# A change to a kernel

A Trainium2 kernel in Tile for eight cores. Each change is traced through the code before it is run; then its result is given, and at the end why.

## The inputs

From the reference program:

~~~python
D_MODEL = 1024
BATCH = 1
SEQ = 1024
DEPTH = 1
MIX_WIDTH = D_MODEL
SGU_GROUPS = 4
SGU_CH = D_MODEL // 8
SGU_WIDTH = SGU_GROUPS * SGU_CH
CHUNK = 128
DIFF_HEADS = 4
DIFF_QK_DIM = D_MODEL // 16
DIFF_V_DIM = 2 * DIFF_QK_DIM
DIFF_QK_WIDTH = DIFF_HEADS * 2 * DIFF_QK_DIM
DIFF_WIDTH = DIFF_HEADS * DIFF_V_DIM
Q_BLOCK = 128
IN_WIDTH = 2 * SGU_WIDTH + 2 * DIFF_QK_WIDTH + DIFF_WIDTH
MEM_LEN = 256
MEM_HEADS = 4
MEM_HEAD_DIM = D_MODEL // MEM_HEADS
MEM_WIDTH = MEM_HEADS * MEM_HEAD_DIM
N_GROUPS = 4
EXPERTS_PER_GROUP = 8
N_EXPERTS = N_GROUPS * EXPERTS_PER_GROUP
TOP_K = 2
D_EXPERT = D_MODEL // 2
EXPERT_BLOCK = 128
RMS_EPS = 1e-6
LN_EPS = 1e-5
kernel_name = "hymba_sgu_diffattn_alibi_memxattn_hmoe"
~~~

The reference program's inputs, by name, type and shape, before any split over the cores:

~~~text
x: bfloat16 [1, 1024, 1024]
mem: bfloat16 [1, 256, 1024]
norm_mix: bfloat16 [1, 1024]
w_in: bfloat16 [1, 1024, 2560]
sgu_ln_g: bfloat16 [1, 4, 128]
sgu_ln_b: bfloat16 [1, 4, 128]
sgu_w: bfloat16 [1, 4, 128, 128]
sgu_b: bfloat16 [1, 4, 128]
lambda_q1: bfloat16 [1, 64]
lambda_k1: bfloat16 [1, 64]
lambda_q2: bfloat16 [1, 64]
lambda_k2: bfloat16 [1, 64]
diff_subln: bfloat16 [1, 128]
w_out: bfloat16 [1, 1024, 1024]
norm_xq: bfloat16 [1, 1024]
norm_mem: bfloat16 [1, 1024]
w_q_mem: bfloat16 [1, 1024, 1024]
w_kv_mem: bfloat16 [1, 1024, 2048]
w_o_mem: bfloat16 [1, 1024, 1024]
norm_ffn: bfloat16 [1, 1024]
w_router_group: bfloat16 [1, 1024, 4]
b_router_group: bfloat16 [1, 4]
w_router_expert: bfloat16 [1, 1024, 32]
b_router_expert: bfloat16 [1, 32]
w_gate: bfloat16 [1, 32, 1024, 512]
w_up: bfloat16 [1, 32, 1024, 512]
w_down: bfloat16 [1, 32, 512, 1024]
norm_final: bfloat16 [1024]
~~~

## The kernel

This version passes the check below. Parts that the changes do not touch are left out, as marked.

~~~python
import numpy as np
import concourse.bass as bass
import concourse.tile as tile
from concourse import mybir
from contextlib import ExitStack
from concourse.replica_groups import get_cc_xor_peer_info
F32 = mybir.dt.float32
BF = mybir.dt.bfloat16
F16 = mybir.dt.float16
I32 = mybir.dt.int32
ACT = mybir.ActivationFunctionType
ALU = mybir.AluOpType
AX = mybir.AxisListType
ENG = mybir.EngineType
G8 = [list(range(8))]
C = 24
C0 = 16
C1 = C - C0
A2A = "R p S f -> S p R f"
def input_shard_spec():
    a = ("core_a", "core_b", "hbm")
    return {"x": (None, a, None)}
def kernel(tc, ins, outs):
    with tc.manual_schedule(engines={ENG.PE, ENG.Activation, ENG.DVE, ENG.Pool, ENG.SP}):
        body(tc, ins, outs)
def body(tc, ins, outs):
    nc = tc.nc
    pid_sp = nc.sync.partition_id()
    pid_pl = nc.gpsimd.partition_id()
    with ExitStack() as es:
        cst = es.enter_context(tc.sbuf_pool(name="cst", bufs=1))
        wts = es.enter_context(tc.sbuf_pool(name="wts", bufs=1))
        act = es.enter_context(tc.sbuf_pool(name="act", bufs=1))
        psp = es.enter_context(tc.psum_pool(name="ps", bufs=1))
        esA = ExitStack()
        pA = esA.enter_context(tc.sbuf_pool(name="pA", bufs=1))
        def k4(shape, dt, name):
            return pA.tile(shape, dt, tag="k4", bufs=4, name=name)
        def ps(shape=(128, 512), dt=F32):
            return psp.tile(list(shape), dt, tag="ps", bufs=8, name="pst")
        def small(shape, dt=F32, name="sm"):
            return act.tile(list(shape), dt, name=name)
        def load(dst, src, after=None, **kw):
            d = nc.sync.dma_start(out=dst, in_=src, **kw)
            if after is not None:
                tc.add_manual_dep(d.ins, after.ins.name,
                                  mybir.DependencyInfo(mybir.DependencyClass.Sync, mybir.DependencyReason.DATA), reason="pace")
            return d
        dummy = cst.tile([128, 1], F32, name="dummy")
        def mark():
            return nc.gpsimd.memset(dummy[:], 0.0)
        def bigw(name):
            return wts.tile([128, 8, 1024], BF, tag="bigw", bufs=4, name=name)
        def w8(name, shape):
            return wts.tile(shape, BF, tag="w8", bufs=3, name=name)
        x = pA.tile([128, 1024], BF, name="x")
        load(x[:], ins["x"][0])
        gmx = cst.tile([8, 128], BF, name="gmx")
        load(gmx[:], ins["norm_mix"][0].rearrange("(k p) -> k p", p=128))
        w_in = ins["w_in"][0].rearrange("(k p) n -> p k n", p=128)
        w_qk = bigw("w_qk")
        gl = cst.tile([29, 128], BF, name="gl")
        sgw = wts.tile([128, 4, 128], BF, name="sgw")
        lng = pA.tile([128, 512], BF, name="lng")
        lnb = pA.tile([128, 512], BF, name="lnb")
        lamv = pA.tile([128, 4, 64], BF, name="lamv")
        load(w_qk[:, 0:2], w_in[:, 0:2, 1024:2048])
        load(w_qk[:, 2:4], w_in[:, 2:4, 1024:2048])
        for i, k in enumerate(("norm_mem", "norm_xq", "norm_ffn")):
            load(gl[8 * i:8 * i + 8], ins[k][0].rearrange("(k p) -> k p", p=128))
        load(w_qk[:, 4:6], w_in[:, 4:6, 1024:2048])
        load(w_qk[:, 6:8], w_in[:, 6:8, 1024:2048])
        w_v = w8("w_v", [128, 8, 512])
        load(w_v[:], w_in[:, :, 2048:2560])
        load(gl[24:25], ins["diff_subln"][0:1])
        load(gl[25:29], ins["sgu_b"][0])
        for i, k in enumerate(("lambda_q1", "lambda_k1", "lambda_q2", "lambda_k2")):
            load(lamv[:, i], ins[k][0].partition_broadcast(128))
        w_uv = bigw("w_uv")
        mem = k4([128, 2, 1024], BF, "mem")
        load(mem[:], ins["mem"][0].rearrange("(m p) d -> p m d", p=128))
        w_kv = wts.tile([128, 8, 256], BF, name="w_kv")
        wkv_d = ins["w_kv_mem"][0].rearrange("(k p) n -> p k n", p=128)
        load(w_kv[:, :, 0:128], wkv_d[:, :, bass.ds(pid_sp * 128, 128)])
        load(w_kv[:, :, 128:256], wkv_d[:, :, bass.ds(pid_sp * 128 + 1024, 128)])
        load(sgw[:], ins["sgu_w"][0].rearrange("g t s -> t g s"))
        load(lng[:], ins["sgu_ln_g"][0].rearrange("g c -> (g c)").partition_broadcast(128))
        load(lnb[:], ins["sgu_ln_b"][0].rearrange("g c -> (g c)").partition_broadcast(128))
        load(w_uv[:, 0:4], w_in[:, 0:4, 0:1024])
        load(w_uv[:, 4:8], w_in[:, 4:8, 0:1024])
        tab = np.zeros((8, 4), np.float32)
        for c in range(8):
            tab[c, 0] = 2.0 ** (-2.0 * (c // 2 + 1))
        tabd = nc.inline_tensor(tab, name="core_table")
        pc = cst.tile([128, 4], F32, name="pc")
        nc.gpsimd.dma_start(out=pc[:], in_=tabd[bass.ds(pid_pl, 1), :].rearrange("a b -> (a b)").partition_broadcast(128))
        idf = cst.tile([128, 128], F32, name="idf")
        nc.gpsimd.memset(idf[:], 1.0)
        nc.gpsimd.affine_select(out=idf[:], in_=idf[:], compare_op=ALU.is_equal, fill=0.0, base=0,
                                pattern=[[-1, 128]], channel_multiplier=1)
        mhalf = cst.tile([128, 4], F32, name="mhalf")
        nc.gpsimd.memset(mhalf[:], -0.5)
        idb = cst.tile([128, 128], BF, name="idb")
        nc.vector.tensor_copy(idb[:], idf[:])
        idh = cst.tile([128, 128], F16, name="idh")
        nc.vector.tensor_copy(idh[:], idf[:])
        def powm(out, in_, eps, more=None):
            n = out.free_size() if callable(out.free_size) else out.free_size
            if more is None:
                nc.gpsimd.tensor_scalar(out=out, in0=in_, scalar1=eps, scalar2=None, op0=ALU.add)
            else:
                nc.gpsimd.tensor_scalar(out=out, in0=in_, scalar1=more, scalar2=eps, op0=ALU.add, op1=ALU.add)
            nc.gpsimd.tensor_tensor(out=out, in0=out, in1=mhalf[:, 0:n], op=ALU.pow)
        wz = cst.tile([128, 128], BF, name="wz")
        nc.gpsimd.memset(wz[:], 0.0)
        def warm(n, w=128):
            p = ps()
            for _ in range(n):
                nc.tensor.matmul(p[:, :w], wz[:, 0:128], wz[:, :w], start=True, stop=True)
        junk = act.tile([128, 1024], BF, name="junk")
        def sq(src, n, ms):
            nc.scalar.activation(junk[:, :src.shape[-1]], src, ACT.Square, scale=float(n) ** -0.5, accum_out=ms)
        def mm(out, pairs, start=True, stop=True, chk=False):
            n = len(pairs)
            for i, (l, r) in enumerate(pairs):
                nc.tensor.matmul(out, l, r, start=(start and i == 0), stop=(stop and i == n - 1), skip_group_check=chk)
        def split(hi, lo, src):
            nc.scalar.copy(hi, src)
            nc.vector.tensor_tensor(out=lo, in0=src, in1=hi, op=ALU.subtract)
        def gsplit(hi, lo, src, g):
            nc.scalar.activation(hi, src, ACT.Copy, scale=g)
            nc.vector.scalar_tensor_tensor(out=lo, in0=src, scalar=g, in1=hi, op0=ALU.mult, op1=ALU.subtract)
        def banked(out, make, g, mid=None):
            pp = [ps() for _ in range(4)]
            sl = [pp[k % 4][:, 128 * (k // 4):128 * (k // 4) + 128] for k in range(8)]
            for q in range(2):
                for k in range(4 * q, 4 * q + 4):
                    make(k, sl[k])
                if q and mid:
                    mid()
                for k in range(4 * q, 4 * q + 4):
                    gsplit(out[0][:, k], out[1][:, k], sl[k], g[:, k:k + 1])
        def hilo(name):
            return (act.tile([128, 8, 128], BF, tag="hlh", bufs=2, name=name + "h"),
                    act.tile([128, 8, 128], BF, tag="hll", bufs=2, name=name + "l"))
        def diag(r, name):
            dh = pA.tile([128, 128], BF, tag="dh", bufs=3, name=name + "h")
            dl = pA.tile([128, 128], BF, tag="dl", bufs=3, name=name + "l")
            nc.vector.tensor_scalar(out=dh[:], in0=idf[:], scalar1=r, scalar2=None, op0=ALU.mult)
            nc.vector.scalar_tensor_tensor(out=dl[:], in0=idf[:], scalar=r, in1=dh[:], op0=ALU.mult, op1=ALU.subtract)
            return dh[:], dl[:]
        warm(34)
        pg = ps((128, 1024), BF)
        nc.tensor.transpose(pg[:, 0:8], gmx[:], idb[0:8, 0:8])
        gTm = cst.tile([128, 8], F32, name="gTm")
        nc.vector.tensor_copy(gTm[:], pg[:, 0:8])
        ms = small([128, 1], name="msx")
        ms_b = small([128, 1], name="msx_b")
        nc.vector.tensor_tensor_reduce(out=junk[:, 512:1024], in0=x[:, 512:1024], in1=x[:, 512:1024], scale=1.0 / 1024, scalar=0.0,
                                       op0=ALU.mult, op1=ALU.add, accum_out=ms_b[:])
        sq(x[:, 0:512], 1024, ms[:])
        powm(ms[:], ms[:], 1e-6, ms_b[:])
        dg = diag(ms[:], "dgx")
        hT = hilo("hT")
        banked(hT, lambda k, p: mm(p, [(x[:, 128 * k:128 * k + 128], d) for d in dg]), gTm)
        mm_ = small([128, 2], name="msm")
        for m in range(2):
            sq(mem[:, m], 1024, mm_[:, m:m + 1])
        ioi = k4([128, 1024], I32, "ioi")
        nc.gpsimd.iota(ioi[:], pattern=[[1, 1024]], base=-896, channel_multiplier=-1)
        bias = pA.tile([128, 1024], F32, name="bias")
        nc.vector.tensor_copy(bias[:], ioi[:])
        nc.vector.tensor_scalar(out=bias[:], in0=bias[:], scalar1=pc[:, 0:1], scalar2=None, op0=ALU.mult)
        nc.gpsimd.affine_select(out=bias[:, 896:1024], in_=bias[:, 896:1024], compare_op=ALU.is_ge, fill=-1e30,
                                base=0, pattern=[[-1, 128]], channel_multiplier=1)
        tri = cst.tile([128, 128], BF, name="tri")
        nc.gpsimd.memset(tri[:], 1.0)
        nc.gpsimd.affine_select(out=tri[:], in_=tri[:], compare_op=ALU.is_gt, fill=0.0, base=0,
                                pattern=[[1, 128]], channel_multiplier=-1)
        onesb = cst.tile([128, 128], BF, name="onesb")
        nc.gpsimd.memset(onesb[:], 1.0)
        ioc_i = cst.tile([128, C], I32, name="ioc_i")
        nc.gpsimd.iota(ioc_i[:], pattern=[[1, C]], base=1, channel_multiplier=0)
        ioc = cst.tile([128, C], F32, name="ioc")
        nc.gpsimd.tensor_copy(ioc[:], ioc_i[:])
        powm(mm_[:], mm_[:], 1e-6)
        dgm = [diag(mm_[:, m:m + 1], "dgm%d" % m) for m in range(2)]
        pq, pk = ps(), ps()
        for k in range(8):
            for t in range(2):
                for b, (p, off) in enumerate(((pq, 0), (pk, 512))):
                    for h in range(4):
                        nc.tensor.matmul(p[:, 128 * h:128 * h + 128], w_qk[:, k, off + 128 * h:off + 128 * h + 128], hT[t][:, k],
                                         start=(k == 0 and t == 0 and h == 0), stop=(k == 7 and t == 1 and h == 3),
                                         skip_group_check=True)
        pg = ps((128, 1024), BF)
        nc.tensor.transpose(pg[:, 0:29], gl[:], idb[0:29, 0:29])
        gT = cst.tile([128, 29], F32, name="gT")
        nc.vector.tensor_copy(gT[:], pg[:, 0:29])
        g_mem, g_xq, g_ffn = gT[:, 0:8], gT[:, 8:16], gT[:, 16:24]
        sgbT = gT[:, 25:29]
        gsub = cst.tile([128, 1], F32, name="gsub")
        nc.vector.tensor_scalar(out=gsub[:], in0=gT[:, 24:25], scalar1=0.8, scalar2=None, op0=ALU.mult)
        qk = [pA.tile([64, 8, 128], BF, tag="qk", bufs=4, name="qk%d" % i) for i in range(4)]
        for s in range(2):
            for b, p in ((0, pq), (2, pk)):
                src = p[64 * s:64 * s + 64].rearrange("p (h t) -> p h t", h=4)
                hi, lo = qk[b][:, s::2], qk[b + 1][:, s::2]
                sc = 0.125 if b == 0 else 1.0
                nc.scalar.activation(hi, src, ACT.Copy, scale=sc)
                nc.vector.scalar_tensor_tensor(out=lo, in0=src, scalar=sc, in1=hi, op0=ALU.mult, op1=ALU.subtract)
        Q = pA.tile([128, 8, 128], BF, name="Q")
        K = pA.tile([128, 8, 128], BF, name="K")
        KL = pA.tile([64, 8, 128], BF, name="KL")
        V = pA.tile([128, 8, 2, 128], BF, name="V")
        KV = pA.tile([128, 8, 4, 256], BF, name="KV")
        with tc.collective(replica_groups=G8, shared_outs=[Q[:], K[:], KL[:], V[:], KV[:]], sems=3) as cc:
            s_qk, s_v, s_kv = cc.sems
            qh, ql, kh, kl = qk
            for o, i in ((Q[0:64], qh), (K[0:64], kh), (K[64:128], kh), (Q[64:128], ql), (KL[:], kl)):
                cc.remote_dma_broadcast_einops(o, i[:], remote_sem=s_qk, rearrange=A2A)
            cc.wait_inc(s_qk, 80, acquire=[Q[:], K[:], KL[:]])
            vd = pA.tile([128, 8, 2, 128], BF, tag="vo", name="vd")
            p = ps()
            mm(p[:], [(hT[i][:, k], w_v[:, k]) for k in range(8) for i in range(2)])
            pv = p[:].rearrange("p (h d) -> p h d", h=4)
            nc.scalar.copy(vd[:, 0::2, 0], pv)
            nc.vector.tensor_tensor(out=vd[:, 0::2, 1], in0=pv, in1=vd[:, 0::2, 0], op=ALU.subtract)
            nc.vector.tensor_copy(vd[:, 1::2], vd[:, 0::2])
            cc.remote_dma_broadcast_einops(V[:].rearrange("p r a d -> p r (a d)"), vd[:].rearrange("p r a d -> p r (a d)"),
                                           remote_sem=s_v, rearrange=A2A)
            cc.wait_inc(s_v, 16, acquire=[V[:]])
            m_v = mark()
            w_out = bigw("w_out")
            wo_d = ins["w_out"][0].rearrange("(k p) n -> p k n", p=128)
            load(w_out[:, 0:4], wo_d[:, 0:4], after=m_v)
            load(w_out[:, 4:8], wo_d[:, 4:8])
            w_q = bigw("w_q")
            wq_d = ins["w_q_mem"][0].rearrange("(k p) n -> p k n", p=128)
            load(w_q[:, 0:4], wq_d[:, 0:4])
            load(w_q[:, 4:8], wq_d[:, 4:8])
            mnh = pA.tile([128, 8, 256], BF, tag="mo", bufs=2, name="mnh")
            mnl = pA.tile([128, 8, 256], BF, tag="mo", bufs=2, name="mnl")
            gv = pA.tile([128, 4, 128], F32, name="gv")
            uu = pA.tile([128, 512], F32, name="uu")
            def gate(n):
                p = ps()
                mm(p[:], [(hT[i][:, k], w_uv[:, k, 512 - 512 * n:1024 - 512 * n]) for k in range(8) for i in range(2)])
                nc.scalar.activation((gv[:].rearrange("p g c -> p (g c)"), uu[:])[n], p[:], ACT.Gelu)
            osend = [None]
            st = {}
            def S(i):
                nk = (i + 1) * 128
                sb = k4([128, 1024], F32, "sb")
                mxs = small([128, 2], name="mxs%d" % i)
                nch = (nk + 511) // 512
                for c in range(nch):
                    w = min(512, nk - 512 * c)
                    kb = slice(4 * c, 4 * c + w // 128)
                    p = ps()
                    mm(p[:, :w], [(Q[:, i], K[:, kb]), (Q[0:64, i], KL[:, kb])])
                    nc.vector.tensor_tensor_reduce(out=sb[:, 512 * c:512 * c + w], in0=p[:, :w],
                                                   in1=bias[:, 1024 - nk + 512 * c:1024 - nk + 512 * c + w],
                                                   scale=1.0, scalar=-3e38, op0=ALU.add, op1=ALU.max, accum_out=mxs[:, c:c + 1])
                nmx = small([128, 1], name="nmx%d" % i)
                nc.vector.tensor_reduce(out=nmx[:], in_=mxs[:, :nch], axis=AX.X, op=ALU.max, negate=True)
                pr = pA.tile([128, 1024], F16, tag="pr", bufs=3, name="pr")
                sm = small([128, 1], name="smx%d" % i)
                nc.scalar.activation(pr[:, :nk], sb[:, :nk], ACT.Exp, bias=nmx[:], accum_out=sm[:])
                st[i] = [pr, sm]
            def T(i):
                pr, sm = st[i]
                nk = (i + 1) * 128
                pT = ps((128, 1024), F16)
                for b in range(i + 1):
                    nc.tensor.transpose(pT[:, 128 * b:128 * b + 128], pr[:, 128 * b:128 * b + 128], idh[:])
                pts = pA.tile([128, 1024], F16, tag="pts", bufs=2, name="pts")
                nc.vector.tensor_copy(pts[:, :nk], pT[:, :nk])
                co = small([128, 1], name="co%d" % i)
                nc.vector.reciprocal(co[:], sm[:])
                st[i] = [pts, co]
            def P(i):
                pts, co = st[i]
                if i == 7:
                    osend[0] = pA.tile([128, 8, 128], F32, tag="mo", bufs=2, name="osend")
                po = ps((128, 128))
                mm(po[:], [(pts[:, 128 * b:128 * b + 128], V[:, b, a]) for b in range(i + 1) for a in range(2)])
                nc.scalar.activation(osend[0][:, i], po[:], ACT.Copy, scale=co[:])
            def mem_norm(dgs):
                for q in range(2):
                    pp = ps(), ps()
                    for j in range(4):
                        k = 4 * q + j
                        for m in range(2):
                            o = 256 * (j // 2) + 128 * m
                            mm(pp[j % 2][:, o:o + 128], [(mem[:, m, 128 * k:128 * k + 128], d) for d in dgs[m]])
                    for j in range(4):
                        k = 4 * q + j
                        o = 256 * (j // 2)
                        gsplit(mnh[:, k], mnl[:, k], pp[j % 2][:, o:o + 256], g_mem[:, k:k + 1])
            kvs = pA.tile([128, 4, 256], BF, name="kvs")
            def mem_k():
                p = ps()
                mm(p[:, :256], [(w_kv[:, k, 0:128], t[:, k]) for k in range(8) for t in (mnh, mnl)])
                split(kvs[:, 0], kvs[:, 1], p[:, :256])
            def mem_v():
                p = ps()
                for m in range(2):
                    sl = slice(128 * m, 128 * m + 128)
                    mm(p[:, sl], [(t[:, k, sl], w_kv[:, k, 128:256]) for k in range(8) for t in (mnh, mnl)])
                split(kvs[:, 2], kvs[:, 3], p[:, :256])
            wsT = pA.tile([128, 4, 128], BF, name="wsT")
            vnh = pA.tile([128, 512], BF, tag="qk", bufs=4, name="vnh")
            vnl = pA.tile([128, 512], BF, tag="qk", bufs=4, name="vnl")
            ao = uu
            vnf = gv[:].rearrange("p g c -> p (g c)")
            def sgu_w():
                pw = ps((128, 1024), BF)
                for g in range(4):
                    nc.tensor.transpose(pw[:, 128 * g:128 * g + 128], sgw[:, g], idb[:])
                nc.scalar.copy(wsT[:].rearrange("p g t -> p (g t)"), pw[:, :512])
                nc.gpsimd.affine_select(out=wsT[:], in_=wsT[:], compare_op=ALU.is_ge, fill=0.0, base=0,
                                        pattern=[[0, 4], [1, 128]], channel_multiplier=-1)
            mv = small([128, 4, 2], name="mv")
            lr = small([128, 4], name="lr")
            def sgu_stats():
                st6 = small([128, 4, 6], name="st6")
                for g in range(4):
                    nc.vector.bn_stats(out=st6[:, g], in_=gv[:, g])
                    nc.vector.bn_aggr(out=mv[:, g], in_=st6[:, g])
                nc.gpsimd.tensor_copy(lr[:], mv[:, :, 1])
                powm(lr[:], lr[:], 1e-5)
            def sgu_ln():
                for g in range(4):
                    nc.vector.tensor_scalar(out=gv[:, g], in0=gv[:, g], scalar1=mv[:, g, 0:1], scalar2=lr[:, g:g + 1],
                                            op0=ALU.subtract, op1=ALU.mult)
                nc.gpsimd.tensor_tensor(out=vnf, in0=vnf, in1=lng[:], op=ALU.mult)
                nc.gpsimd.tensor_tensor(out=vnf, in0=vnf, in1=lnb[:], op=ALU.add)
            def sgu_mm():
                split(vnh[:], vnl[:], vnf)
                p = ps()
                for g in range(4):
                    sl = slice(128 * g, 128 * g + 128)
                    mm(p[:, sl], [(wsT[:, g], vnh[:, sl]), (wsT[:, g], vnl[:, sl])])
                for g in range(4):
                    sl = slice(128 * g, 128 * g + 128)
                    nc.vector.scalar_tensor_tensor(out=ao[:, sl], in0=p[:, sl], scalar=sgbT[:, g:g + 1], in1=uu[:, sl],
                                                   op0=ALU.add, op1=ALU.mult)
            cT = hilo("cT")
            def a_T():
                p = ps()
                for j in range(4):
                    nc.tensor.transpose(p[:, 128 * j:128 * j + 128], ao[:, 128 * j:128 * j + 128], idf[:])
                split(cT[0][:, 0:4], cT[1][:, 0:4], p[:].rearrange("p (j t) -> p j t", j=4))
            mem_norm(dgm)
            gate(0)
            sgu_w()
            sgu_stats()
            gate(1)
            sgu_ln()
            lp = small([128, 2, 64], name="lp")
            nc.vector.tensor_tensor(out=lp[:], in0=lamv[:, 0::2], in1=lamv[:, 1::2], op=ALU.mult)
            ld = small([128, 2], name="ld")
            nc.vector.tensor_reduce(out=ld[:], in_=lp[:], axis=AX.X, op=ALU.add)
            le = small([128, 2], name="le")
            nc.scalar.activation(le[:], ld[:], ACT.Exp)
            lam = small([128, 1], name="lam")
            nc.vector.tensor_tensor(out=lam[:], in0=le[:, 0:1], in1=le[:, 1:2], op=ALU.subtract)
            nc.vector.tensor_scalar(out=lam[:], in0=lam[:], scalar1=0.2, scalar2=-1.0, op0=ALU.add, op1=ALU.mult)
            S(7)
            S(6)
            mem_k()
            S(5)
            mem_v()
            cc.remote_dma_broadcast_einops(KV[:].rearrange("p r a d -> p r (a d)"), kvs[:].rearrange("p a d -> p (a d)"),
                                           remote_sem=s_kv, repeat="R p f -> S p R f")
            cc.wait_inc(s_kv, 16, acquire=[KV[:]])
            m_kv = mark()
            T(7)
            sgu_mm()
        S(4)
        P(7)
        T(6)
        S(3)
        P(6)
        a_T()
        T(5)
        S(2)
        P(5)
        T(4)
        S(1)
        P(4)
        T(3)
        S(0)
        P(3)
        T(2)
        T(1)
        P(2)
        T(0)
        P(1)
        P(0)
        w_o = bigw("w_o")
        wom_d = ins["w_o_mem"][0].rearrange("(k p) n -> p k n", p=128)
        load(w_o[:, 0:4], wom_d[:, 0:4], after=m_kv)
        load(w_o[:, 4:8], wom_d[:, 4:8])
        orecv = pA.tile([128, 8, 128], F32, tag="vo", name="orecv")
# ... lines 407 to 411 left out
        brt = cst.tile([128, 36], BF, name="brt")
        load(brt[:, 0:4], ins["b_router_group"][0].partition_broadcast(128), after=m_o)
        load(brt[:, 4:36], ins["b_router_expert"][0].partition_broadcast(128))
        w_r = wts.tile([128, 8, 36], BF, name="w_r")
        load(w_r[:, :, 0:4], ins["w_router_group"][0].rearrange("(k p) n -> p k n", p=128))
        load(w_r[:, :, 4:36], ins["w_router_expert"][0].rearrange("(k p) n -> p k n", p=128))
        wg_d = ins["w_gate"][0].rearrange("e (k p) f -> e p k f", p=128)
        wu_d = ins["w_up"][0].rearrange("e (k p) f -> e p k f", p=128)
        wd_d = ins["w_down"][0].rearrange("e (k p) f -> e p k f", p=128)
        WE = {}
        def load_expert(e, parts="gud"):
            if "g" in parts:
                WE[e] = [bigw("wgu"), None]
            if "d" in parts:
                WE[e][1] = w8("wd", [128, 4, 1024])
            for c, d in (("g", wg_d), ("u", wu_d), ("d", wd_d)):
                if c in parts:
                    t = {"g": WE[e][0][:, :, 0:512], "u": WE[e][0][:, :, 512:1024], "d": WE[e][1] and WE[e][1][:]}[c]
                    load(t, d[bass.ds(pid_sp + 8 * e, 1)].rearrange("o p k f -> p (o k) f"))
        load_expert(0)
        px = ps(), ps()
        for n in range(2):
            sl = slice(512 * n, 512 * n + 512)
            mm(px[n][:], [(cT[i][:, k], w_out[:, k, sl]) for k in range(4) for i in range(2)], stop=False)
        warm(32)
        oo = k4([128, 4, 128], F32, "oo")
        oms = small([128, 4], name="oms")
        for h in range(2):
            nc.vector.scalar_tensor_tensor(out=oo[:, 2 * h:2 * h + 2], in0=orecv[:, 4 * h + 1:4 * h + 4:2], scalar=lam[:],
                                           in1=orecv[:, 4 * h:4 * h + 4:2], op0=ALU.mult, op1=ALU.add)
        for g in range(4):
            sq(oo[:, g], 128, oms[:, g:g + 1])
        powm(oms[:], oms[:], 1e-6)
        for g in range(4):
            if g % 2:
                nc.scalar.activation(oo[:, g], oo[:, g], ACT.Copy, scale=oms[:, g:g + 1])
            else:
                nc.vector.tensor_scalar(out=oo[:, g], in0=oo[:, g], scalar1=oms[:, g:g + 1], scalar2=None, op0=ALU.mult)
        pp = ps(), ps()
        for g in range(4):
            nc.tensor.transpose(pp[g // 2][:, 128 * (g % 2):128 * (g % 2) + 128], oo[:, g], idf[:])
        for h in range(2):
            sl = slice(4 + 2 * h, 6 + 2 * h)
            gsplit(cT[0][:, sl], cT[1][:, sl], pp[h][:, 0:256].rearrange("p (j t) -> p j t", j=2), gsub[:])
        def residual(px, lhs, w, ks, res, name, gcols, tT, pool_work=None):
            o = act.tile([128, 1024], F32, tag="big", bufs=2, name=name)
            ms2 = small([128, 2], name="ms_" + name)
            for n in range(2):
                sl = slice(512 * n, 512 * n + 512)
                mm(px[n][:], [(lhs[i][:, k], w[:, k, sl]) for k in ks for i in range(2)], start=False)
                nc.vector.tensor_tensor(out=o[:, sl], in0=px[n][:], in1=res[:, sl], op=ALU.add)
                if n == 0:
                    sq(o[:, sl], 1024, ms2[:, 0:1])
            banked(tT, lambda k, p: nc.tensor.transpose(p, o[:, 128 * k:128 * k + 128], idf[:]), gcols,
                   mid=lambda: sq(o[:, 512:1024], 1024, ms2[:, 1:2]))
            if pool_work:
                pool_work(o)
            r = small([128, 1], name="r_" + name)
            powm(r[:], ms2[:, 0:1], 1e-6, ms2[:, 1:2])
            return o, r
        xT = hilo("xT")
        x1, r1 = residual(px, cT, w_out, range(4, 8), x, "x1", g_xq, xT)
        load_expert(1)
        rs = small([128, 1], name="rs1")
        nc.vector.tensor_scalar(out=rs[:], in0=r1[:], scalar1=1.0 / 16, scalar2=None, op0=ALU.mult)
        qT = hilo("qT")
        oT = (pA.tile([128, 8, 128], BF, tag="qk", bufs=4, name="oTh"), pA.tile([128, 8, 128], BF, tag="qk", bufs=4, name="oTl"))
        mp = pA.tile([128, 4, 256], F16, tag="qk", bufs=4, name="mp")
        mpT = pA.tile([128, 8, 128], F16, tag="qk", bufs=4, name="mpT")
        px2 = []
        def mA(hp):
            p = ps()
            for k in range(8):
                for t in range(2):
                    for j in range(4):
                        jj = 4 * hp + j
                        nc.tensor.matmul(p[:, 128 * j:128 * j + 128], w_q[:, k, 128 * jj:128 * jj + 128], xT[t][:, k],
                                         start=(k == 0 and t == 0 and j == 0), stop=(k == 7 and t == 1 and j == 3),
                                         skip_group_check=True)
            for a in range(2):
                sl = slice(4 * hp + 2 * a, 4 * hp + 2 * a + 2)
                split(qT[0][:, sl], qT[1][:, sl], p[:, 256 * a:256 * a + 256].rearrange("p (j t) -> p j t", j=2))
# ... lines 494 to 507 left out
        def mC(hd):
            pT = ps((128, 1024), F16)
            for b in range(2):
                nc.tensor.transpose(pT[:, 128 * b:128 * b + 128], mp[:, hd, 128 * b:128 * b + 128], idh[:])
            nc.vector.tensor_copy(mpT[:, 2 * hd:2 * hd + 2].rearrange("p b t -> p (b t)"), pT[:, 0:256])
        def mD(hd):
            p = ps((128, 256))
            for j in range(2):
                R = 2 * hd + j
                mm(p[:, 128 * j:128 * j + 128],
                   [(KV[:, R, 2 + a, 128 * m:128 * m + 128], mpT[:, 2 * hd + m]) for m in range(2) for a in range(2)])
            sl = slice(2 * hd, 2 * hd + 2)
            split(oT[0][:, sl], oT[1][:, sl], p[:].rearrange("p (j t) -> p j t", j=2))
        def mE(hd):
            for n in range(2):
                sl = slice(512 * n, 512 * n + 512)
                mm(px2[n][:], [(oT[i][:, k], w_o[:, k, sl]) for k in (2 * hd, 2 * hd + 1) for i in range(2)],
                   start=(hd == 0), stop=False)
# ... lines 526 to 547 left out
        gffr = pC.tile([128, 1024], BF, name="gffr")
        load(gffr[:], ins["norm_ffn"][0].partition_broadcast(128))
        tb = pC.tile([128, 1024], BF, name="tb")
        x2g = []
        def scale_x2(o):
            x2g.append(act.tile([128, 1024], F32, tag="big", bufs=2, name="x2g"))
            for n in range(2):
                sl = slice(512 * n, 512 * n + 512)
                nc.gpsimd.tensor_tensor(out=x2g[0][:, sl], in0=o[:, sl], in1=gffr[:, sl], op=ALU.mult)
# ... lines 557 to 577 left out
        ab = pC.tile([128, 32], BF, name="ab")
# ... lines 579 to 595 left out
        D0 = pC.tile([128, 4, 8, C0], BF, name="D0")
        D1 = pC.tile([128, 4, 8, C1], BF, name="D1")
        slv = slot[:].rearrange("p (e s) -> p e s", e=4)
        def onehot(D, e, lo, n):
            nc.vector.tensor_tensor(out=D[:, e], in0=slv[:, e].unsqueeze(2).broadcast_to([128, 8, n]),
                                    in1=ioc[:, lo:lo + n].unsqueeze(1).broadcast_to([128, 8, n]), op=ALU.is_equal)
        gfin = pC.tile([128, 1024], BF, name="gfin")
        xs0 = pC.tile([128, 4, 8, 8, C0], BF, name="xs0")
        xr0 = pC.tile([128, 4, 8, 8, C0], BF, name="xr0")
        xs1 = pC.tile([128, 8, 4, 8, C1], BF, name="xs1")
        xr1 = pC.tile([128, 8, 4, 8, C1], BF, name="xr1")
        cnt = small([1, 8, 4], name="cnt")
        cntr = small([1, 8, 4], name="cntr")
        ys1 = pC.tile([8 * C1, 4, 1024], BF, name="ys1")
        with tc.collective(replica_groups=G8, shared_outs=[xr0[:], xr1[:], cntr[:]], sems=6) as cc:
# ... lines 611 to 632 left out
            HC, YS = {}, {}
            def GU(e):
                wgu, wd = WE[e]
                hc = pC.tile([128, 4, 8 * C0], BF, tag="hc", bufs=2, name="hc")
                pgt, put = ps(), ps()
                for p, o in ((pgt, 0), (put, 512)):
                    for m in range(4):
                        f = o + 128 * m
                        mm(p[:, 128 * m:128 * m + 128], [(wgu[:, k, f:f + 128], xr0[:, e, :, k]) for k in range(8)])
                sg = pC.tile([128, 512], F32, tag="sg", bufs=2, name="sg")
                nc.scalar.activation(sg[:], pgt[:], ACT.Silu)
                nc.vector.tensor_tensor(out=hc[:].rearrange("p m c -> p (m c)"), in0=put[:], in1=sg[:], op=ALU.mult)
                HC[e] = hc
# ... lines 646 to 668 left out
        WHY = "only compared"
# ... lines 670 to 679 left out
        W = small([128, 32], name="W")
# ... lines 681 to 683 left out
        dwc = pC.tile([128, 4, 8, C0], BF, name="dwc")
        dwd = pC.tile([128, 4, 8, C1], BF, name="dwd")
# ... lines 686 to 688 left out
        cm0 = pC.tile([8 * C0, 4, 128], BF, name="cm0")
        cm1 = pC.tile([8 * C1, 4, 128], BF, name="cm1")
        def combine_mats():
            for cm, dw, n in ((cm0, dwc, 8 * C0), (cm1, dwd, 8 * C1)):
                p0 = ps((128, 1024), BF)
                for e in range(4):
                    nc.tensor.transpose(p0[0:n, 128 * e:128 * e + 128], dw[:, e].rearrange("p r c -> p (r c)"), idb[:])
                nc.vector.tensor_copy(cm[:].rearrange("p e t -> p (e t)"), p0[0:n, :512])
        y0r = pC.tile([8 * C0, 4, 1024], BF, name="y0r")
        y1r = pC.tile([8 * C1, 4, 1024], BF, name="y1r")
        pc_ = []
        def DN(e, cc):
            wgu, wd = WE[e]
            ys0 = pC.tile([128, 1024], BF, tag="ys0", bufs=2, name="ys0")
            for n in range(2):
                sl = slice(512 * n, 512 * n + 512)
                p = ps()
                mm(p[:], [(HC[e][:, m], wd[:, m, sl]) for m in range(4)])
                if n:
                    nc.vector.tensor_copy(ys0[:, sl], p[:])
                else:
                    nc.scalar.copy(ys0[:, sl], p[:])
            cc.remote_dma_broadcast_einops(y0r[:, e], ys0[:], remote_sem=cc.sems[e], rearrange="R (S c) f -> S (R c) f")
        def TIER1(e, cc):
# ... lines 713 to 716 left out
            with tc.If(filled > C0):
                hc = pC.tile([128, 4, n1], BF, tag="hc1", name="hc1")
# ... lines 719 to 723 left out
                sg = pC.tile([128, 4 * n1], F32, tag="sg1", name="sg1")
# ... lines 725 to 736 left out
        def SPILL():
            wgu, wd = WE[0]
            most = nc.values_load(flg[:, 4:5], min_val=0, max_val=128, skip_runtime_bounds_check_because=WHY)
            with tc.If(most > C):
                tbT = pC.tile([128, 8, 128], BF, tag="tbT", name="tbT")
# ... lines 742 to 748 left out
                with tc.For_i(0, 32) as ex:
                    for t, d in ((wgu[:, :, 0:512], wg_d), (wgu[:, :, 512:1024], wu_d), (wd[:], wd_d)):
                        nc.sync.dma_start(out=t, in_=d[bass.ds(ex, 1)].rearrange("o p k f -> p (o k) f"))
                    wcol = pC.tile([128, 1], F32, tag="wcol", name="wcol")
                    nc.vector.tensor_copy(wcol[:], wov[:, bass.ds(ex, 1)])
                    hc = pC.tile([128, 4, 128], BF, tag="hcs", name="hcs")
# ... lines 755 to 759 left out
                    sg = pC.tile([128, 512], F32, tag="sgs", name="sgs")
# ... lines 761 to 767 left out
        def CB(e):
            for n in range(2):
                sl = slice(512 * n, 512 * n + 512)
                mm(pc_[n][:], [(cm0[:, e], y0r[:, e, sl])], start=(e == 0), stop=False)
            for n in range(2):
                sl = slice(512 * n, 512 * n + 512)
                mm(pc_[n][:], [(cm1[:, e], y1r[:, e, sl])], start=False, stop=(e == 3))
# ... lines 775 to 795 left out
        x3 = act.tile([128, 1024], F32, tag="big", bufs=2, name="x3")
        ms3 = small([128, 2], name="ms3")
        r3 = small([128, 1], name="r3")
        fo = pC.tile([128, 1024], BF, name="fo")
        o = outs[0][0].rearrange("(r p) f -> p r f", p=128)
        NP = 4
        PW = 1024 // NP
# ... lines 803 to 833 left out
~~~

## The check

Each version is built for the chip and then run in the instruction-level simulator with its race detector on. The run must end, and the outputs must be finite and agree with the reference within bounds. A version can fail by a data race, a semaphore race, a deadlock, NaN or inf, wrong values, a read of memory that it has not written, or a refusal by the build. The simulator fills memory that was never written with NaN and refuses most reads of bytes that still belong to an earlier tile. Tile gives a tile its slot at its first write; tiles of one tag take their slots in the order in which the code first writes them, while other ready work may be reordered; a deadlock over slots is found when the kernel is built.

## Change 1, to the kernel above

~~~diff
--- before.py
+++ after.py
@@ -56,7 +56,7 @@
         x = pA.tile([128, 1024], BF, name="x")
         load(x[:], ins["x"][0])
         gmx = cst.tile([8, 128], BF, name="gmx")
-        load(gmx[:], ins["norm_mix"][0].rearrange("(k p) -> k p", p=128))
+        nc.scalar.dma_start(out=gmx[:], in_=ins["norm_mix"][0].rearrange("(k p) -> k p", p=128))
         w_in = ins["w_in"][0].rearrange("(k p) n -> p k n", p=128)
         w_qk = bigw("w_qk")
         gl = cst.tile([29, 128], BF, name="gl")
@@ -72,22 +72,22 @@
         load(w_qk[:, 6:8], w_in[:, 6:8, 1024:2048])
         w_v = w8("w_v", [128, 8, 512])
         load(w_v[:], w_in[:, :, 2048:2560])
+        w_uv = bigw("w_uv")
+        load(w_uv[:, :, 512:1024], w_in[:, :, 512:1024])
+        mem = k4([128, 2, 1024], BF, "mem")
+        load(mem[:], ins["mem"][0].rearrange("(m p) d -> p m d", p=128))
         load(gl[24:25], ins["diff_subln"][0:1])
         load(gl[25:29], ins["sgu_b"][0])
-        for i, k in enumerate(("lambda_q1", "lambda_k1", "lambda_q2", "lambda_k2")):
-            load(lamv[:, i], ins[k][0].partition_broadcast(128))
-        w_uv = bigw("w_uv")
-        mem = k4([128, 2, 1024], BF, "mem")
-        load(mem[:], ins["mem"][0].rearrange("(m p) d -> p m d", p=128))
+        load(w_uv[:, :, 0:512], w_in[:, :, 0:512])
+        load(sgw[:], ins["sgu_w"][0].rearrange("g t s -> t g s"))
+        load(lng[:], ins["sgu_ln_g"][0].rearrange("g c -> (g c)").partition_broadcast(128))
+        load(lnb[:], ins["sgu_ln_b"][0].rearrange("g c -> (g c)").partition_broadcast(128))
         w_kv = wts.tile([128, 8, 256], BF, name="w_kv")
         wkv_d = ins["w_kv_mem"][0].rearrange("(k p) n -> p k n", p=128)
         load(w_kv[:, :, 0:128], wkv_d[:, :, bass.ds(pid_sp * 128, 128)])
         load(w_kv[:, :, 128:256], wkv_d[:, :, bass.ds(pid_sp * 128 + 1024, 128)])
-        load(sgw[:], ins["sgu_w"][0].rearrange("g t s -> t g s"))
-        load(lng[:], ins["sgu_ln_g"][0].rearrange("g c -> (g c)").partition_broadcast(128))
-        load(lnb[:], ins["sgu_ln_b"][0].rearrange("g c -> (g c)").partition_broadcast(128))
-        load(w_uv[:, 0:4], w_in[:, 0:4, 0:1024])
-        load(w_uv[:, 4:8], w_in[:, 4:8, 0:1024])
+        for i, k in enumerate(("lambda_q1", "lambda_k1", "lambda_q2", "lambda_k2")):
+            load(lamv[:, i], ins[k][0].partition_broadcast(128))
         tab = np.zeros((8, 4), np.float32)
         for c in range(8):
             tab[c, 0] = 2.0 ** (-2.0 * (c // 2 + 1))
@@ -102,6 +102,8 @@
         nc.gpsimd.memset(mhalf[:], -0.5)
         idb = cst.tile([128, 128], BF, name="idb")
         nc.vector.tensor_copy(idb[:], idf[:])
+        onesb = cst.tile([128, 128], BF, name="onesb")
+        nc.gpsimd.memset(onesb[:], 1.0)
         idh = cst.tile([128, 128], F16, name="idh")
         nc.vector.tensor_copy(idh[:], idf[:])
         def powm(out, in_, eps, more=None):
@@ -130,8 +132,8 @@
         def gsplit(hi, lo, src, g):
             nc.scalar.activation(hi, src, ACT.Copy, scale=g)
             nc.vector.scalar_tensor_tensor(out=lo, in0=src, scalar=g, in1=hi, op0=ALU.mult, op1=ALU.subtract)
-        def banked(out, make, g, mid=None):
-            pp = [ps() for _ in range(4)]
+        def banked(out, make, g, mid=None, dt=F32):
+            pp = [ps((128, 512 if dt == F32 else 1024), dt) for _ in range(4)]
             sl = [pp[k % 4][:, 128 * (k // 4):128 * (k // 4) + 128] for k in range(8)]
             for q in range(2):
                 for k in range(4 * q, 4 * q + 4):
@@ -154,18 +156,21 @@
         nc.tensor.transpose(pg[:, 0:8], gmx[:], idb[0:8, 0:8])
         gTm = cst.tile([128, 8], F32, name="gTm")
         nc.vector.tensor_copy(gTm[:], pg[:, 0:8])
-        ms = small([128, 1], name="msx")
+        hT = hilo("hT")
+        banked(hT, lambda k, p: nc.tensor.transpose(p, x[:, 128 * k:128 * k + 128], idb[:]), gTm, dt=BF)
+        rx = small([128, 1], name="rx")
         ms_b = small([128, 1], name="msx_b")
         nc.vector.tensor_tensor_reduce(out=junk[:, 512:1024], in0=x[:, 512:1024], in1=x[:, 512:1024], scale=1.0 / 1024, scalar=0.0,
                                        op0=ALU.mult, op1=ALU.add, accum_out=ms_b[:])
-        sq(x[:, 0:512], 1024, ms[:])
-        powm(ms[:], ms[:], 1e-6, ms_b[:])
-        dg = diag(ms[:], "dgx")
-        hT = hilo("hT")
-        banked(hT, lambda k, p: mm(p, [(x[:, 128 * k:128 * k + 128], d) for d in dg]), gTm)
-        mm_ = small([128, 2], name="msm")
-        for m in range(2):
-            sq(mem[:, m], 1024, mm_[:, m:m + 1])
+        sq(x[:, 0:512], 1024, rx[:])
+        powm(rx[:], rx[:], 1e-6, ms_b[:])
+        dgx = diag(rx[:], "dgx")
+        Rx = cst.tile([128, 1, 128], F32, name="Rx")
+        def spread(out, dgs):
+            p = ps()
+            for m, dg in enumerate(dgs):
+                mm(p[:, 128 * m:128 * m + 128], [(onesb[:], d) for d in dg])
+            nc.vector.tensor_copy(out, p[:, 0:128 * len(dgs)])
         ioi = k4([128, 1024], I32, "ioi")
         nc.gpsimd.iota(ioi[:], pattern=[[1, 1024]], base=-896, channel_multiplier=-1)
         bias = pA.tile([128, 1024], F32, name="bias")
@@ -177,14 +182,10 @@
         nc.gpsimd.memset(tri[:], 1.0)
         nc.gpsimd.affine_select(out=tri[:], in_=tri[:], compare_op=ALU.is_gt, fill=0.0, base=0,
                                 pattern=[[1, 128]], channel_multiplier=-1)
-        onesb = cst.tile([128, 128], BF, name="onesb")
-        nc.gpsimd.memset(onesb[:], 1.0)
         ioc_i = cst.tile([128, C], I32, name="ioc_i")
         nc.gpsimd.iota(ioc_i[:], pattern=[[1, C]], base=1, channel_multiplier=0)
         ioc = cst.tile([128, C], F32, name="ioc")
         nc.gpsimd.tensor_copy(ioc[:], ioc_i[:])
-        powm(mm_[:], mm_[:], 1e-6)
-        dgm = [diag(mm_[:, m:m + 1], "dgm%d" % m) for m in range(2)]
         pq, pk = ps(), ps()
         for k in range(8):
             for t in range(2):
@@ -193,6 +194,8 @@
                         nc.tensor.matmul(p[:, 128 * h:128 * h + 128], w_qk[:, k, off + 128 * h:off + 128 * h + 128], hT[t][:, k],
                                          start=(k == 0 and t == 0 and h == 0), stop=(k == 7 and t == 1 and h == 3),
                                          skip_group_check=True)
+            if k == 5:
+                spread(Rx[:, 0], [dgx])
         pg = ps((128, 1024), BF)
         nc.tensor.transpose(pg[:, 0:29], gl[:], idb[0:29, 0:29])
         gT = cst.tile([128, 29], F32, name="gT")
@@ -202,13 +205,15 @@
         gsub = cst.tile([128, 1], F32, name="gsub")
         nc.vector.tensor_scalar(out=gsub[:], in0=gT[:, 24:25], scalar1=0.8, scalar2=None, op0=ALU.mult)
         qk = [pA.tile([64, 8, 128], BF, tag="qk", bufs=4, name="qk%d" % i) for i in range(4)]
-        for s in range(2):
-            for b, p in ((0, pq), (2, pk)):
-                src = p[64 * s:64 * s + 64].rearrange("p (h t) -> p h t", h=4)
-                hi, lo = qk[b][:, s::2], qk[b + 1][:, s::2]
-                sc = 0.125 if b == 0 else 1.0
-                nc.scalar.activation(hi, src, ACT.Copy, scale=sc)
-                nc.vector.scalar_tensor_tensor(out=lo, in0=src, scalar=sc, in1=hi, op0=ALU.mult, op1=ALU.subtract)
+        qkf = k4([128, 2, 4, 128], F32, "qkf")
+        for b, p in ((0, pq), (1, pk)):
+            nc.vector.scalar_tensor_tensor(out=qkf[:, b], in0=p[:].rearrange("p (h t) -> p h t", h=4), scalar=0.125 if b == 0 else 1.0,
+                                           in1=Rx[:].broadcast_to([128, 4, 128]), op0=ALU.mult, op1=ALU.mult)
+        for b in range(2):
+            for s in range(2):
+                src, hi, lo = qkf[64 * s:64 * s + 64, b], qk[2 * b][:, s::2], qk[2 * b + 1][:, s::2]
+                nc.scalar.copy(hi, src)
+                nc.vector.tensor_tensor(out=lo, in0=src, in1=hi, op=ALU.subtract)
         Q = pA.tile([128, 8, 128], BF, name="Q")
         K = pA.tile([128, 8, 128], BF, name="K")
         KL = pA.tile([64, 8, 128], BF, name="KL")
@@ -224,8 +229,7 @@
             p = ps()
             mm(p[:], [(hT[i][:, k], w_v[:, k]) for k in range(8) for i in range(2)])
             pv = p[:].rearrange("p (h d) -> p h d", h=4)
-            nc.scalar.copy(vd[:, 0::2, 0], pv)
-            nc.vector.tensor_tensor(out=vd[:, 0::2, 1], in0=pv, in1=vd[:, 0::2, 0], op=ALU.subtract)
+            gsplit(vd[:, 0::2, 0], vd[:, 0::2, 1], pv, rx[:])
             nc.vector.tensor_copy(vd[:, 1::2], vd[:, 0::2])
             cc.remote_dma_broadcast_einops(V[:].rearrange("p r a d -> p r (a d)"), vd[:].rearrange("p r a d -> p r (a d)"),
                                            remote_sem=s_v, rearrange=A2A)
@@ -246,7 +250,7 @@
             def gate(n):
                 p = ps()
                 mm(p[:], [(hT[i][:, k], w_uv[:, k, 512 - 512 * n:1024 - 512 * n]) for k in range(8) for i in range(2)])
-                nc.scalar.activation((gv[:].rearrange("p g c -> p (g c)"), uu[:])[n], p[:], ACT.Gelu)
+                nc.scalar.activation((gv[:].rearrange("p g c -> p (g c)"), uu[:])[n], p[:], ACT.Gelu, scale=rx[:])
             osend = [None]
             st = {}
             def S(i):
@@ -286,29 +290,34 @@
                 po = ps((128, 128))
                 mm(po[:], [(pts[:, 128 * b:128 * b + 128], V[:, b, a]) for b in range(i + 1) for a in range(2)])
                 nc.scalar.activation(osend[0][:, i], po[:], ACT.Copy, scale=co[:])
-            def mem_norm(dgs):
-                for q in range(2):
-                    pp = ps(), ps()
-                    for j in range(4):
-                        k = 4 * q + j
-                        for m in range(2):
-                            o = 256 * (j // 2) + 128 * m
-                            mm(pp[j % 2][:, o:o + 128], [(mem[:, m, 128 * k:128 * k + 128], d) for d in dgs[m]])
-                    for j in range(4):
-                        k = 4 * q + j
-                        o = 256 * (j // 2)
-                        gsplit(mnh[:, k], mnl[:, k], pp[j % 2][:, o:o + 256], g_mem[:, k:k + 1])
+            rm = small([128, 2], name="rm")
+            def mem_stats():
+                for m in range(2):
+                    sq(mem[:, m], 1024, rm[:, m:m + 1])
+                powm(rm[:], rm[:], 1e-6)
+            def mem_T():
+                pp = [ps((128, 1024), BF) for _ in range(4)]
+                sl = [pp[k % 4][:, 256 * (k // 4):256 * (k // 4) + 256] for k in range(8)]
+                for k in range(8):
+                    for m in range(2):
+                        nc.tensor.transpose(sl[k][:, 128 * m:128 * m + 128], mem[:, m, 128 * k:128 * k + 128], idb[:])
+                for k in range(8):
+                    gsplit(mnh[:, k], mnl[:, k], sl[k], g_mem[:, k:k + 1])
             kvs = pA.tile([128, 4, 256], BF, name="kvs")
             def mem_k():
                 p = ps()
                 mm(p[:, :256], [(w_kv[:, k, 0:128], t[:, k]) for k in range(8) for t in (mnh, mnl)])
-                split(kvs[:, 0], kvs[:, 1], p[:, :256])
+                kf = k4([128, 256], F32, "kf")
+                nc.vector.tensor_tensor(out=kf[:], in0=p[:, :256], in1=Rm[:], op=ALU.mult)
+                split(kvs[:, 0], kvs[:, 1], kf[:])
             def mem_v():
-                p = ps()
+                p = ps(), ps()
                 for m in range(2):
                     sl = slice(128 * m, 128 * m + 128)
-                    mm(p[:, sl], [(t[:, k, sl], w_kv[:, k, 128:256]) for k in range(8) for t in (mnh, mnl)])
-                split(kvs[:, 2], kvs[:, 3], p[:, :256])
+                    mm(p[m][:, 0:128], [(t[:, k, sl], w_kv[:, k, 128:256]) for k in range(8) for t in (mnh, mnl)])
+                for m in range(2):
+                    sl = slice(128 * m, 128 * m + 128)
+                    gsplit(kvs[:, 2, sl], kvs[:, 3, sl], p[m][:, 0:128], rm[:, m:m + 1])
             wsT = pA.tile([128, 4, 128], BF, name="wsT")
             vnh = pA.tile([128, 512], BF, tag="qk", bufs=4, name="vnh")
             vnl = pA.tile([128, 512], BF, tag="qk", bufs=4, name="vnl")
@@ -337,7 +346,6 @@
                 nc.gpsimd.tensor_tensor(out=vnf, in0=vnf, in1=lng[:], op=ALU.mult)
                 nc.gpsimd.tensor_tensor(out=vnf, in0=vnf, in1=lnb[:], op=ALU.add)
             def sgu_mm():
-                split(vnh[:], vnl[:], vnf)
                 p = ps()
                 for g in range(4):
                     sl = slice(128 * g, 128 * g + 128)
@@ -352,11 +360,15 @@
                 for j in range(4):
                     nc.tensor.transpose(p[:, 128 * j:128 * j + 128], ao[:, 128 * j:128 * j + 128], idf[:])
                 split(cT[0][:, 0:4], cT[1][:, 0:4], p[:].rearrange("p (j t) -> p j t", j=4))
-            mem_norm(dgm)
+            mem_stats()
             gate(0)
+            mem_T()
             sgu_w()
             sgu_stats()
             gate(1)
+            dgm = [diag(rm[:, m:m + 1], "dgm%d" % m) for m in range(2)]
+            Rm = k4([128, 256], F32, "Rm")
+            spread(Rm[:], dgm)
             sgu_ln()
             lp = small([128, 2, 64], name="lp")
             nc.vector.tensor_tensor(out=lp[:], in0=lamv[:, 0::2], in1=lamv[:, 1::2], op=ALU.mult)
@@ -370,6 +382,7 @@
             S(7)
             S(6)
             mem_k()
+            split(vnh[:], vnl[:], vnf)
             S(5)
             mem_v()
             cc.remote_dma_broadcast_einops(KV[:].rearrange("p r a d -> p r (a d)"), kvs[:].rearrange("p a d -> p (a d)"),
@@ -378,23 +391,23 @@
             m_kv = mark()
             T(7)
             sgu_mm()
+            T(6)
         S(4)
         P(7)
-        T(6)
+        T(5)
         S(3)
         P(6)
-        a_T()
-        T(5)
+        T(4)
         S(2)
         P(5)
-        T(4)
+        T(3)
         S(1)
         P(4)
-        T(3)
+        T(2)
         S(0)
         P(3)
-        T(2)
         T(1)
+        a_T()
         P(2)
         T(0)
         P(1)
~~~

### Trace

1. Hunks, in order.
 - `gmx` is loaded from the ACT queue. The SP loads are reordered; `w_uv` (bigw) comes in column halves.
 - `onesb` is set earlier. `banked` gains `dt`.
 - `hT` becomes unnormalised `x*g`, from bf16 transposes.
 - `rx`, `dgx`, `Rx` and `spread` are new. The old `mm_` statistics go.
 - `spread(Rx[:, 0], [dgx])` runs at `k == 5`.
 - `qkf` (k4, 4 bufs) takes the scaled q/k; the hi/lo split reads it.
 - `vd` uses `gsplit` with `rx`; `gate` uses `scale=rx[:]`.
 - `mem_norm` becomes `mem_stats` and `mem_T`. `mem_k` uses `kf` and `Rm` (k4); `mem_v` uses two banks.
 - `split(vnh...)` moves after `mem_k`; `T` moves up one place; `a_T` moves down.

2. Loads. `w_uv[:, :, 512:1024]` and `w_uv[:, :, 0:512]` cover all 8x1024. `gate(0)` reads columns 512:1024 and `gate(1)` reads 0:512, both written. bigw takes `w_qk, w_uv, w_out, w_q`, then `w_o` in the slot of `w_qk`; the order is unchanged. `gmx` is an ordinary DRAM to SBUF copy; the Trainium skill's DMA page allows issue from ACT. Nothing is lost here.

3. `banked` with `dt=BF`. Four tiles [128,1024] bf16 are 2048 bytes, one bank each. k=0 uses columns 0:128 of bank 0, k=4 columns 128:256 of bank 0, k=7 columns 128:256 of bank 3. Input and output are both bf16, with unit step and even runs, so each element lands at its place. ACT and VectorE may read bf16 from PSUM. The second half writes banks the first `gsplit`s read; Tile serialises a same-bank pair of engines. Clean.

4. Does dropping the normalisation from `hT` reach every consumer? There are three. q/k are channel by token and are multiplied by `Rx`; `onesb.T @ diag(rx)` gives `Rx[p,t] = rx[t]`, so the token sits on the right axis. v is token by channel, and `gsplit(..., pv, rx[:])` scales per partition. `gate` applies `scale=rx[:]` before Gelu, again token on partition. All three are restored.

5. `rx` itself: `sq(x[:, 0:512])` plus `ms_b` for 512:1024, then `powm` gives (sum+1e-6)^-0.5. `junk` halves are disjoint. `dgx` takes slot 0 of `dh`/`dl` (3 bufs), the two `dgm` slots 1 and 2. `onesb` is written by Pool before `spread` reads it.

6. PSUM at `k == 5`. Slots by first write: warm 0, pg 1, banked 2-5, `pq` 6, `pk` 7, `spread` p reuses a freed one. Its `start=True` clears only its own bank, so `pq` and `pk` keep their bits. PE waits there for DVE's diag, which precedes on DVE any work needing `pq`. No cycle.

7. k4 order: `mem`, `ioi`, `qkf`, `Rm`, sb7, sb6, `kf`, sb5. Bytes: `mem` 2x1024x2 = 4096; `qkf` 2x4x128x4 = 4096. sb7, sb6 and `kf` have the slots of `mem`, `ioi` and `qkf` to take, last read by `mem_T`, the `bias` copy and the splits, all issued earlier; sb5 comes after the last read of `Rm`, by `mem_k` just before. Sb4 follows the Exp of S(7). No slot deadlock.

8. `qkf` operands. The first op has `in0` in PSUM and `Rx` broadcast to [128,4,128]; all start at partition 0. Then:
 `src, hi, lo = qkf[64 * s:64 * s + 64, b], qk[2 * b][:, s::2], ...`
 `nc.vector.tensor_tensor(out=lo, in0=src, in1=hi, op=ALU.subtract)`.
 For s=0, `src` starts at partition 0 and `hi` at 0. For s=1, `src` starts at 64 and `hi` (a [64,8,128] tile) at 0. Is that legal? Before, `src` was `p[64 * s:...]` in PSUM, so only `hi` was an SBUF input. Now both are SBUF tensors in different quadrants (2 and 0), for b=0 and b=1.

9. The Trainium skill's Vector engine page says the compiler back end compares the start partitions of the SBUF inputs of `tensor_tensor` and refuses the instruction with NCC_IBIR297 when they differ. The exceptions it names concern pointer scalars in PSUM and do not apply. Against that, Tile makes later DVE instructions that could hang with such an instruction wait for it, so the hang is covered and the tracing layer accepts it. That does not lift the back end's check: the version is built for the chip, and these two instructions (s=1, b=0 and b=1) carry 64 against 0. The ACT copy of the same `src` has one tensor input and is unaffected. The suspicion stands.

10. Memory branch. `mem_T` writes 256 columns per k at offset 0 or 256 of four bf16 banks; k=7 ends at column 512 of 1024. `mnh`/`mnl` hold `mem*g`. K is channel by token times `Rm[p,t] = rm[t]`, m=0 in 0:128, m=1 in 128:256. V is token by channel with `rm[:, m:m + 1]`. `kvs` layout is as before. `Rm` and `dgm` are bound before `mem_k()` is called.

11. The moved calls. `vnh`/`vnl` (qk tag, 4 slots) reuse slots of the `qk` tiles after their sends, issued long before; `vnf` is final after `sgu_ln`. `pts` (2 slots): T7 a, T6 b, P7, T5 a, P6, T4 b, and so on to T0 b after P2. Every T(i) follows S(i), and each reuse follows its P. `pr` (3 slots): S4 follows T7, S3 follows T6. `a_T` follows `sgu_mm` and precedes the use of `cT` in `px`. Space grows by `Rx`, 512 bytes; the total cannot be formed from the printed lines.

12. Weighing. Data flow, slots, semaphores and scaling all hold. The one fault is the mixed-partition `tensor_tensor` on `qkf` and `hi`, which does not depend on the schedule and is met at the build. What remains uncertain is whether this build applies that check, given that Tile provides ordering for such instructions. The forecast is a refusal by the build.

Verdict before the run: the build refuses it (chance of passing: 40 in 100).

### Result

The version passed the check.

## Why change 1 passed

A near version was refused by the build:

~~~text
ValueError: Not enough space for pool "pA" with 91 kb per partition, max_allocated=0 in MemoryType.SB. There was 89.0625 kb per partition left
Pool allocated at kernel.py:36
~~~

From that version to this one:

~~~diff
--- before.py
+++ after.py
@@ -292,10 +292,8 @@
                 nc.scalar.activation(osend[0][:, i], po[:], ACT.Copy, scale=co[:])
             rm = small([128, 2], name="rm")
-            Rm = pA.tile([128, 256], F32, name="Rm")
             def mem_stats():
                 for m in range(2):
                     sq(mem[:, m], 1024, rm[:, m:m + 1])
                 powm(rm[:], rm[:], 1e-6)
-                return [diag(rm[:, m:m + 1], "dgm%d" % m) for m in range(2)]
             def mem_T():
                 pp = [ps((128, 1024), BF) for _ in range(4)]
@@ -307,8 +305,8 @@
                     gsplit(mnh[:, k], mnl[:, k], sl[k], g_mem[:, k:k + 1])
             kvs = pA.tile([128, 4, 256], BF, name="kvs")
-            kf = pA.tile([128, 256], F32, name="kf")
             def mem_k():
                 p = ps()
                 mm(p[:, :256], [(w_kv[:, k, 0:128], t[:, k]) for k in range(8) for t in (mnh, mnl)])
+                kf = k4([128, 256], F32, "kf")
                 nc.vector.tensor_tensor(out=kf[:], in0=p[:, :256], in1=Rm[:], op=ALU.mult)
                 split(kvs[:, 0], kvs[:, 1], kf[:])
@@ -363,5 +361,5 @@
                     nc.tensor.transpose(p[:, 128 * j:128 * j + 128], ao[:, 128 * j:128 * j + 128], idf[:])
                 split(cT[0][:, 0:4], cT[1][:, 0:4], p[:].rearrange("p (j t) -> p j t", j=4))
-            dgm = mem_stats()
+            mem_stats()
             gate(0)
             mem_T()
@@ -369,4 +367,6 @@
             sgu_stats()
             gate(1)
+            dgm = [diag(rm[:, m:m + 1], "dgm%d" % m) for m in range(2)]
+            Rm = k4([128, 256], F32, "Rm")
             spread(Rm[:], dgm)
             sgu_ln()
~~~

The place most likely to break is the space of `pA`, and what keeps it right is that the new fp32 intermediates borrow `k4` slots: `Rm = k4([128, 256], F32, "Rm")` and `kf = k4([128, 256], F32, "kf")`. Tiles of one tag share their slots, each sized to the largest tile. `ioi` already makes a slot 1024 × 4 = 4096 bytes, so the 1024-byte `Rm` and `kf` and the 4096-byte `qkf` add nothing.

The near version gave `Rm` and `kf` their own `pA` tiles, 1 KiB each. The message gives 91 kb wanted and 89.0625 kb left, a shortfall of 1.9375 kb. Removing 2 KiB leaves 89 kb, so about 0.0625 kb (64 bytes) remains. The deciding rule is the message's space check together with Tile's tag sharing.

Sharing adds an order: `mem`, `ioi`, `qkf`, `Rm`, sb7, sb6, `kf`, sb5 over four slots. Each tile after the fourth follows the last reader of the tile whose slot it takes: `mem_T`, the `bias` copy of `ioi` and the q/k splits all come before sb7 in the code, and the multiply in `mem_k` before sb5. No slot deadlock arises.

The values hold because `hT` is left without its per-token factor and `Rx`, `gsplit(..., pv, rx[:])` and `scale=rx[:]` restore that factor in q/k, v and the gates; `Rm` and `rm` do the same for the memory keys and values.

The trace in hindsight. Step 9 went wrong. It took `nc.vector.tensor_tensor(out=lo, in0=src, in1=hi, op=ALU.subtract)`, with `src` at partition 64 and `hi` at 0, and assumed that this build applies the refusal NCC_IBIR297. The partitions were read correctly. Step 12 repeats the assumption when it calls this the one fault, met at the build.

The skill page does say that the compiler back end refuses such a `tensor_tensor`; this build accepted it, so the check's build did not apply that refusal to these two instructions. What spoke against the forecast beforehand is Tile's stated handling: it makes later DVE instructions that can hang with such an instruction wait. Step 9 cited this and then set it aside. The pass does not show what the chip would do with them.

Step 11 reduced space to `Rx`'s 512 bytes. It was right that the total could not be formed, but it did not say that `k4` is what keeps `qkf`, `Rm` and `kf` from enlarging `pA`. Step 7 recounts the first-write order and the bytes correctly.

To carry over. When a change adds intermediates to a nearly full pool, check whether they share an existing tag without enlarging its slot, then follow that tag's first-write order. For a VectorE op whose SBUF inputs start in different quadrants, separate Tile's handling from the back end's refusal before forecasting a failed build.
